# A change to a kernel

A Trainium2 kernel in raw Bass. Each change is traced through the code before it is run; then its result is given, and at the end why.

## The inputs

From the reference program:

~~~python
D_MODEL = 1024
BATCH = 1
SEQ = 1024
DEPTH = 1
CHUNK = 64
Q_BLOCK = 128
EPS = 1e-6
GLA_HEADS = 4
GLA_DK = 64
GLA_DV = 128
GLA_RANK = 16
GLA_TAU = 16.0
SB_HEADS = 8
SB_DH = 64
MEM_LEN = 256
MEM_HEADS = 4
MEM_DH = D_MODEL // MEM_HEADS
PEER_HEADS = 8
PEER_NKEYS = 128
PEER_N = PEER_NKEYS * PEER_NKEYS
PEER_DQ = 256
PEER_TOPK = 16
PEER_TOK_BLOCK = 128
GLA_QK = GLA_HEADS * GLA_DK
GLA_V = GLA_HEADS * GLA_DV
SB_W = SB_HEADS * SB_DH
MIX_W = GLA_V + SB_W
_SPLIT_SIZES = (GLA_QK, GLA_QK, GLA_V, GLA_V, GLA_RANK, SB_W, SB_W, SB_W)
IN_COLS = sum(_SPLIT_SIZES)
kernel_name = "hybrid_gla_stickbreak_peer_block"
_drawn_inputs = setup_inputs
def setup_inputs(seed: int = 0) -> dict:
    key = jax.random.key(seed)
    ks = jax.random.split(key, 24)
    nrm = jax.random.normal
    f32 = jnp.float32
    L, D = DEPTH, D_MODEL
    def gain(k, shape):
        return 1.0 + 0.02 * nrm(k, shape, f32)
    return {
        "x": nrm(ks[0], (BATCH, SEQ, D), f32),
        "mem": nrm(ks[1], (BATCH, MEM_LEN, D), f32),
        "g_mix": gain(ks[2], (L, D)),
        "w_in": nrm(ks[3], (L, D, IN_COLS), f32) * D ** -0.5,
        "w_alpha_up": nrm(ks[4], (L, GLA_RANK, GLA_QK), f32) * GLA_RANK ** -0.5,
        "b_alpha": 0.1 * nrm(ks[5], (L, GLA_QK), f32),
        "g_gla_out": gain(ks[6], (L, GLA_DV)),
        "w_out": nrm(ks[7], (L, MIX_W, D), f32) * MIX_W ** -0.5,
        "g_mem_q": gain(ks[8], (L, D)),
        "g_mem_kv": gain(ks[9], (L, D)),
        "w_mq": nrm(ks[10], (L, D, D), f32) * D ** -0.5,
        "w_mkv": nrm(ks[11], (L, D, 2 * D), f32) * D ** -0.5,
        "w_mo": nrm(ks[12], (L, D, D), f32) * D ** -0.5,
        "g_ffn": gain(ks[13], (L, D)),
        "w_pq": nrm(ks[14], (L, D, PEER_HEADS * PEER_DQ), f32) * D ** -0.5,
        "sub_keys": nrm(ks[15], (L, PEER_HEADS, 2, PEER_NKEYS, PEER_DQ // 2), f32) * (PEER_DQ // 2) ** -0.5,
        "peer_u": nrm(ks[16], (L, PEER_N, D), f32) * D ** -0.5,
        "peer_v": nrm(ks[17], (L, PEER_N, D), f32) * (PEER_HEADS * PEER_TOPK) ** -0.5,
        "g_final": gain(ks[18], (D,)),
    }
def setup_inputs(seed=0):
    import zlib
    import numpy as np
    out = dict(_drawn_inputs(seed))
    spreads = {}
    factors = {'g_mix': 2.894,
     'b_alpha': 3.241,
     'g_gla_out': 6.735,
     'g_mem_q': 8.0,
     'g_mem_kv': 8.0,
     'g_ffn': 64.0,
     'g_final': 8.446}
    for name, (base, spread) in spreads.items():
        noise = np.random.default_rng([zlib.crc32(name.encode()), seed]).standard_normal(out[name].shape)
        drawn = base * np.exp(spread * noise) if base else spread * noise
        out[name] = __import__('jax').numpy.asarray(drawn.astype(out[name].dtype))
    for name, factor in factors.items():
        out[name] = (out[name] * factor).astype(out[name].dtype)
    return out
~~~

## The kernel

This version passes the check below. Parts that the changes do not touch are left out, as marked.

~~~python
from contextlib import ExitStack
import concourse.bass as bass
from concourse import mybir
F32 = mybir.dt.float32
F32R = mybir.dt.float32r
U32 = mybir.dt.uint32
ALU = mybir.AluOpType
ACT = mybir.ActivationFunctionType
AX = mybir.AxisListType.X
ds = bass.ds
P = 128
SEQ = 1024
D = 1024
KT = D // P
NB = SEQ // P
HALF = 512
EPS = 1e-6
GLA_HEADS, GLA_DK, GLA_DV, RANK, TAU = 4, 64, 128, 16, 16.0
# ... lines 19 to 21 left out
SB_HEADS, SB_DH = 8, 64
MEM, MEM_HEADS, MEM_DH = 256, 4, 256
MB = MEM // P
PH, NKEYS, TOPK = 8, 128, 16
# ... lines 26 to 28 left out
T_VG, T_OG, T_VS, NTOK = 0, 1, 2, 3
class Chain:
    def __init__(self, eng, sem):
        self.eng, self.sem, self.n = eng, sem, 0
# ... lines 33 to 44 left out
        self.nc, self.ctx = nc, ctx
# ... lines 46 to 50 left out
    def sem(self, name):
        self.phase_sems.append(self.nc.alloc_semaphore(name=name))
        return self.phase_sems[-1]
    def end_phase(self):
        self.stale, self.phase_sems = self.phase_sems, []
        for s in self.stale:
            self.nc.release_semaphore(s)
        self.following = None
        self.phase += 1
# ... lines 60 to 64 left out
    def clear_stale(self, pool):
        for s in self.stale:
            pool.sem_clear(s)
        pool.sem_inc(self.cleared, 1)
# ... lines 69 to 77 left out
    def sb(self, name, shape, dt=F32, ctx=None, side=None):
        return (ctx or self.ctx).enter_context(self.nc.sbuf_tensor(name, shape, dt, side=side))
# ... lines 80 to 106 left out
def product(nc, out, w, x, start, stop):
    (wh, wl), (xh, xl) = w, x
    nc.tensor.matmul(out, wl, xh, start=start, stop=False)
    nc.tensor.matmul(out, wh, xl, start=False, stop=False)
    return nc.tensor.matmul(out, wh, xh, start=False, stop=stop)
def rstd_steps(link, nc, ms, v, t, y):
    for _ in range(2):
# ... lines 114 to 117 left out
def norm_phase(co, name, tok, nb, gain, place, rstd, loads=(), sums=None):
    nc = co.nc
    sem = lambda n: co.sem(f"{name}_{n}")
    landed = [sem(f"landed{i}") for i in range(len(loads))]
    sums_a, var_ready, guess_ready, rstd_ready = sem("sums_a"), sem("var_ready"), sem("guess_ready"), sem("rstd_ready")
    scaled, turned, gained, hi_ready, act_done, done = (sem("scaled"), sem("turned"), sem("gained"), sem("hi_ready"),
                                                        sem("act_done"), sem("done"))
    parted = sem("parted")
    per = nb // max(1, len(loads))
    S = 2
    with ExitStack() as cx:
        ms = sums or co.sb(f"{name}_ms", [P, nb], ctx=cx)
# ... lines 130 to 133 left out
        pt = [cx.enter_context(nc.psum_tensor(f"{name}_pt{j}", [P, KT, P], F32)) for j in range(S)]
        junk = [cx.enter_context(nc.psum_tensor(f"{name}_junk{j}", [P, D], F32)) for j in range(2)]
        block = cx.enter_context(nc.Block())
        @block.gpsimd
        def _(pool):
            co.clear_stale(pool)
        @block.sync
        def _(sp):
            for s, (dst, src) in zip(landed, loads):
                sp.dma_start(dst, src).then_inc(s, 16)
            co.fetch_upcoming(sp)
# ... lines 145 to 160 left out
            def part(b, s):
                if b == nb - 1:
                    co.high_of_next(act)
                act.wait_ge(gained, b + (1 + S))
                high(nc, place(b)[0], full[:, s, :, :]).then_inc(hi_ready, 1)
# ... lines 166 to 182 left out
            def take(b, s):
                dve.wait_ge(turned, b + (1 + S))
                dve.wait_ge(parted, b + 1)
                nc.vector.tensor_tensor(full[:, s, :, :], pt[s][:, :, :], gain(b).unsqueeze(2).broadcast_to([P, KT, P]),
                                        ALU.mult).then_inc(gained, 1)
            def part(b, s):
                if b == nb - 1:
                    co.low_of_next(dve)
                dve.wait_ge(hi_ready, b + 1)
                low(nc, place(b)[1], full[:, s, :, :], place(b)[0]).then_inc(parted, 1)
            in_turn(nb, take, part)
        @block.tensor
        def _(pe):
            pe.sem_inc(turned, S)
            for b in range(nb):
                s = b % S
                pe.wait_ge(scaled, b + 1)
                pe.wait_ge(gained, b + 1)
                for k in range(KT):
                    last = nc.tensor.transpose(pt[s][:, k, :], xs[:, s, k * P:(k + 1) * P], co.ident[:, :])
                last.then_inc(turned, 1)
    co.end_phase()
class Weights:
    def __init__(self, co, name, ctx, n, per, piece, raw_slots=4, U=4, side=None, split_slots=2, raw=None, later=False):
        self.co, self.n, self.per, self.piece, self.R, self.U = co, n, per, piece, raw_slots, U
        sem = lambda what: co.nc.alloc_semaphore(name=f"{name}_{what}")
        self.landed = [sem(f"landed{j}") for j in range(raw_slots)]
        self.hi_ready, self.ready, self.used = sem("hi_ready"), sem("ready"), sem("used")
# ... lines 211 to 215 left out
    def place(self, ctx, side=None):
        self.hi = self.co.sb(f"{self.name}_hi", [P, self.V, KT * P], F32R, ctx=ctx, side=side)
        self.lo = self.co.sb(f"{self.name}_lo", [P, self.V, KT * P], F32R, ctx=ctx, side=side)
    def ahead(self):
        self.co.upcoming = self.co.following = self
# ... lines 221 to 230 left out
        U, R, n = self.U, self.R, self.n
# ... lines 232 to 248 left out
    def turn(self, n, j):
        return (n - j) * (16 // self.R) + 16 * (j // self.R + 1)
    def lows(self, dve, n, j):
        dve.wait_ge(self.hi_ready, n + 1)
        low(self.co.nc, self.lo[:, j % self.V, :], self.raw[:, j % self.R, :], self.hi[:, j % self.V, :]).then_inc(self.ready, 1)
    def operand(self, j, cols):
        return self.hi[:, j % self.V, cols], self.lo[:, j % self.V, cols]
# ... lines 256 to 260 left out
    bank_full, bank_free = w.used, co.sem(f"{name}_bank_free")
    n_tiles, U = w.n, w.U
    with ExitStack() as cx:
        banks = [cx.enter_context(nc.psum_tensor(f"{name}_bank{j}", [P, HALF], F32)) for j in range(U * parts)]
        block = cx.enter_context(nc.Block())
        @block.gpsimd
        def _(pool):
            co.clear_stale(pool)
        @block.sync
        def _(sp):
            w.loads(sp)
            co.fetch_upcoming(sp)
# ... lines 273 to 285 left out
        def _(act):
            for n in range(w.pre, n_tiles):
                w.highs(act, n, n % U)
            co.high_of_next(act)
# ... lines 290 to 292 left out
            def empty(n, j):
                for h in range(parts):
                    dve.wait_ge(bank_full, parts * n + (2 * parts + h + 1))
                    nc.vector.tensor_copy(out(n, h).rearrange("p o t -> p (o t)"),
                                          banks[parts * j + h][:, 0:step]).then_inc(bank_free, 1)
# ... lines 298 to 305 left out
def token_gemm_phase(co, name, x, nb, w, evac, loads=(), squares=None):
    nc = co.nc
    w.begin()
    piece_done, bank_free = w.used, co.sem(f"{name}_bank_free")
    U = w.U
# ... lines 311 to 314 left out
        banks = [cx.enter_context(nc.psum_tensor(f"{name}_bank{j}", [P, HALF], F32)) for j in range(nb)]
# ... lines 316 to 319 left out
        block = cx.enter_context(nc.Block())
        @block.gpsimd
        def _(pool):
            co.clear_stale(pool)
        @block.sync
        def _(sp):
            def more():
                for dst, src in loads:
                    sp.dma_start(dst, src).then_inc(extra, 16)
            w.loads(sp, more)
            co.fetch_upcoming(sp)
# ... lines 331 to 373 left out
def normed_values_phase(co, xv, piece, gain, place, x, rstd, xs, w_raw, heads):
    nc = co.nc
    sem = lambda n: co.sem(f"values_{n}")
    PAIRS, KP = NB // 2, KT * P // HALF
    PIECES = KT // KP
    S, BANKS = 2, 4
# ... lines 380 to 382 left out
        sem(n) for n in ("squared_a", "squared_v", "sums_a", "var_ready", "logged", "guess_ready", "stepped",
                         "rstd_ready"))
    scaled, turned, gained, hi_ready, lo_ready = (sem(n) for n in ("scaled", "turned", "gained", "hi_ready", "lo_ready"))
    w_hi_ready, w_lo_ready, bank_full, bank_free = (sem(n) for n in ("w_hi_ready", "w_lo_ready", "bank_full", "bank_free"))
    tok = lambda b: co.H[:, b, :]
    pair = lambda p: slice(2 * p, 2 * p + 2)
    with ExitStack() as cx:
        ms, var, tmp = (co.sb(f"values_{n}", [P, NB], ctx=cx) for n in ("ms", "var", "tmp"))
        full = co.sb("values_full", [P, S, KT, P], ctx=cx)
        w_hi, w_lo = (co.sb(f"values_w_{n}", [P, PIECES, KT * P], F32R, ctx=cx) for n in ("hi", "lo"))
        junk_a, junk_v = (heads[:, 0, b:b + 2, :].rearrange("p b c -> p (b c)") for b in (NB - 4, NB - 2))
        pt = [cx.enter_context(nc.psum_tensor(f"values_pt{j}", [P, KT, P], F32)) for j in range(S)]
        banks = [cx.enter_context(nc.psum_tensor(f"values_bank{j}", [P, HALF], F32)) for j in range(BANKS)]
        block = cx.enter_context(nc.Block())
        @block.gpsimd
        def _(pool):
            co.clear_stale(pool)
# ... lines 400 to 433 left out
            def part(b):
                act.wait_ge(gained, b + 1)
                high(nc, place(b)[0], full[:, b % S, :, :]).then_inc(hi_ready, 1)
# ... lines 437 to 472 left out
            def take(b):
                if b >= S:
                    dve.wait_ge(lo_ready, b - S + 1)
                dve.wait_ge(turned, b + 1)
                nc.vector.tensor_tensor(full[:, b % S, :, :], pt[b % S][:, :, :],
                                        gain.unsqueeze(2).broadcast_to([P, KT, P]), ALU.mult).then_inc(gained, 1)
            def part(b):
                dve.wait_ge(hi_ready, b + 1)
                low(nc, place(b)[1], full[:, b % S, :, :], place(b)[0]).then_inc(lo_ready, 1)
            def empty(b):
                dve.wait_ge(bank_full, b + 1)
                nc.vector.tensor_copy(heads[:, 0, b, :], banks[b % BANKS][:, :]).then_inc(bank_free, 1)
# ... lines 485 to 515 left out
            def turn(b):
                pe.wait_ge(scaled, b + 1)
                if b >= S:
                    pe.wait_ge(gained, b - S + 1)
                for k in range(KT):
                    last = nc.tensor.transpose(pt[b % S][:, k, :], xs[:, b % S, k * P:(k + 1) * P], co.ident[:, :])
                last.then_inc(turned, 1)
# ... lines 523 to 547 left out
    def __init__(self, co, name, cx, tok, nb, gain, place, sums, rstd, S, per, xs=None, full=None):
        self.co, self.tok, self.nb, self.gain, self.place, self.S = co, tok, nb, gain, place, S
        self.sums, self.rstd, self.per = sums, rstd, per
# ... lines 551 to 556 left out
        self.pt = [cx.enter_context(co.nc.psum_tensor(f"{name}_pt{j}", [P, KT, P], F32)) for j in range(S)]
# ... lines 558 to 563 left out
        link = Chain(act, self.logged)
        link.n = g
# ... lines 566 to 570 left out
        link = Chain(dve, self.stepped)
        link.n = 8 * g
        dve.wait_ge(self.guess_ready, g + 1)
        of = self.group(g)
# ... lines 575 to 582 left out
    def turn(self, pe, b):
        pe.wait_ge(self.scaled, b + 1)
        if b >= self.S:
            pe.wait_ge(self.gained, b - self.S + 1)
        for k in range(KT):
            last = self.co.nc.tensor.transpose(self.pt[b % self.S][:, k, :], self.xs[:, b % self.S, k * P:(k + 1) * P],
                                               self.co.ident[:, :])
        last.then_inc(self.turned, 1)
    def take(self, dve, b):
        if b >= self.S:
            dve.wait_ge(self.lo_ready, b - self.S + 1)
        dve.wait_ge(self.turned, b + 1)
        self.co.nc.vector.tensor_tensor(self.full[:, b % self.S, :, :], self.pt[b % self.S][:, :, :],
                                        self.gain.unsqueeze(2).broadcast_to([P, KT, P]), ALU.mult).then_inc(self.gained, 1)
# ... lines 597 to 605 left out
    piece_done, bank_free = w.used, co.sem("mixout_bank_free")
    extra, squared, memory_summed = (co.sem(f"mixout_{n}") for n in ("extra", "squared", "memory_summed"))
    U = w.U
    KP = KT * P // HALF
    with ExitStack() as cx:
        banks = [cx.enter_context(nc.psum_tensor(f"mixout_bank{j}", [P, HALF], F32)) for j in range(nb)]
        junk = cx.enter_context(nc.psum_tensor("mixout_junk", [P, D], F32))
        norm = BlocksNorm(co, "memnorm", cx, lambda b: m_tok[:, b, :], MB, gain, m_place, sums[:, 0:MB], rstd, 1, MB)
        block = cx.enter_context(nc.Block())
        @block.gpsimd
        def _(pool):
            co.clear_stale(pool)
        @block.sync
        def _(sp):
            def more():
                for dst, src in loads:
                    sp.dma_start(dst, src).then_inc(extra, 16)
            w.loads(sp, more)
            co.fetch_upcoming(sp)
# ... lines 625 to 696 left out
    bank_full, bank_free = w.used, co.sem("memk_bank_free")
    U, nb, FIRST = w.U, NB // 2, 3
    with ExitStack() as cx:
        banks = [cx.enter_context(nc.psum_tensor(f"memk_bank{j}", [P, HALF], F32)) for j in range(U)]
        norm = BlocksNorm(co, "qnorm", cx, tok, nb, gain, place, sums, rstd, 2, nb, xs, full)
        block = cx.enter_context(nc.Block())
        @block.gpsimd
        def _(pool):
            co.clear_stale(pool)
        @block.sync
        def _(sp):
            w.loads(sp)
            co.fetch_upcoming(sp)
# ... lines 710 to 752 left out
def memory_out_phase(co, parts, nb, w, add, sums, gain, rstd, xs, full):
    nc = co.nc
    w.begin()
    piece_done, bank_free = w.used, co.sem("memout_bank_free")
    squared, summed = co.sem("memout_squared"), co.sem("memout_summed")
    U = w.U
    KP = KT * P // HALF
    tok = lambda b: co.H[:, b, :]
    place = lambda b: [x[:, :, b * P:(b + 1) * P] for x in parts]
    with ExitStack() as cx:
        junk = co.sb("memout_junk", [P, D], ctx=cx)
        banks = [cx.enter_context(nc.psum_tensor(f"memout_bank{j}", [P, HALF], F32)) for j in range(nb)]
        norm = BlocksNorm(co, "ffnnorm", cx, tok, nb, gain, place, sums, rstd, 2, 1, xs, full)
        block = cx.enter_context(nc.Block())
        @block.gpsimd
        def _(pool):
            co.clear_stale(pool)
        @block.sync
        def _(sp):
            w.loads(sp)
            co.fetch_upcoming(sp)
        @block.tensor
        def _(pe):
            def piece(b, n):
                for q in range(KP):
                    k = KP * (n % U) + q
                    last = product(nc, banks[b][:, :], [x[:, k, b * P:(b + 1) * P] for x in parts],
                                   w.operand(n, slice(q * HALF, (q + 1) * HALF)), k == 0, k == KT - 1)
                return last
# ... lines 782 to 815 left out
        def _(dve):
            def empty(c, b):
                dve.wait_ge(piece_done, 2 * nb + U * nb + (b + 1 if c else b + 1 - nb))
                add(c, b, banks[b]).then_inc(bank_free, 1)
# ... lines 820 to 838 left out
def gla_features_phase(co, act_t, w, feat, w_alr, w_up, b_alpha, decay):
    nc = co.nc
    sem = lambda n: co.sem(f"glafeat_{n}")
    w.begin()
    bank_full, bank_free = w.used, sem("bank_free")
    loaded, split, rank_full, rank_ready, gate_full, gate_ready, log_ready, reset_ready, done, act_done = (
        sem(n) for n in ("loaded", "split", "rank_full", "rank_ready", "gate_full", "gate_ready", "log_ready",
                         "reset_ready", "done", "act_done"))
    U = w.U
    blank = sem("blank")
    with ExitStack() as cx:
# ... lines 850 to 854 left out
        gate = co.sb("decay_gate", [P, 2, SEQ], ctx=cx)
# ... lines 856 to 859 left out
        banks = [cx.enter_context(nc.psum_tensor(f"glafeat_bank{j}", [P, HALF], F32)) for j in range(2 * U)]
        pr = cx.enter_context(nc.psum_tensor("decay_pr", [P, SEQ], F32))
        pg = cx.enter_context(nc.psum_tensor("decay_pg", [P, SEQ], F32))
        block = cx.enter_context(nc.Block())
        @block.sync
        def _(sp):
            sp.dma_start(wa, w_alr).then_inc(loaded, 16)
            sp.dma_start(ba[:, :], b_alpha).then_inc(loaded, 16)
            sp.wait_ge(blank, 2)
            for r in (0, LOW):
                sp.dma_start(wu[r:r + RANK, :], w_up).then_inc(loaded, 16)
            w.loads(sp)
            co.fetch_upcoming(sp)
        @block.gpsimd
        def _(pool):
            co.clear_stale(pool)
            pool.memset(wu[:, :], 0.0).then_inc(blank, 1)
            pool.memset(wr[:, :, :].bitcast(F32), 0.0).then_inc(blank, 1)
            pool.memset(keep[:, :], 1.0).then_inc(reset_ready, 1)
            pool.wait_ge(reset_ready, 1)
            pool.memset(keep[:, :].rearrange("p (c t) -> p c t", t=CHUNK)[:, :, 0:1], 0.0).then_inc(reset_ready, 1)
        @block.tensor
        def _(pe):
# ... lines 883 to 892 left out
            def gates(p):
                if p:
                    pe.wait_ge(gate_ready, p)
                else:
                    pe.wait_ge(rank_ready, 2)
                for h in range(2):
                    cols = slice(h * HALF, (h + 1) * HALF)
                    last = nc.tensor.matmul(pg[:, cols], wu[:, p * P:(p + 1) * P], rank_t[:, cols], start=True, stop=True)
                last.then_inc(gate_full, 1)
# ... lines 902 to 918 left out
        def _(act):
# ... lines 920 to 933 left out
            for h in range(2):
                act.wait_ge(rank_full, h + 1)
                nc.scalar.activation(rank_t[:, h * HALF:(h + 1) * HALF], pr[0:WIDE, h * HALF:(h + 1) * HALF],
                                     ACT.Copy).then_inc(rank_ready, 1)
# ... lines 938 to 943 left out
        def _(dve):
            link = Chain(dve, done)
            def empty(n):
                for h in range(2):
                    dve.wait_ge(bank_full, 2 * n + 2 * 2 + h + 1)
                    nc.vector.tensor_copy(feat[:, n, h * HALF:(h + 1) * HALF], banks[2 * (n % U) + h][:, :]).then_inc(bank_free, 1)
            def add(p):
                dve.wait_ge(gate_full, p + 1)
                nc.vector.tensor_scalar(gate[:, p, :], pg[:, :], ba[:, p:p + 1], None, ALU.add).then_inc(gate_ready, 1)
# ... lines 953 to 975 left out
def gla_phase(co, feat, tok, decay, act_t, w, out):
    nc = co.nc
    sem = lambda n: co.sem(f"gla_{n}")
    args, exps, operands, values = sem("args"), sem("exps"), sem("operands"), sem("values")
    scores, turned, turned_sb, masked = sem("scores"), sem("turned"), sem("turned_sb"), sem("masked")
# ... lines 981 to 986 left out
    with ExitStack() as cx:
# ... lines 988 to 1007 left out
        block = cx.enter_context(nc.Block())
# ... lines 1009 to 1011 left out
        def _(sp):
            w.loads(sp)
            co.fetch_upcoming(sp)
        @block.gpsimd
        def _(pool):
# ... lines 1017 to 1023 left out
            def value(b, s):
                pool.tensor_copy(vb[:, s, :], tok[:, T_VG, ds(b, 1), :].rearrange("p o c -> p (o c)")).then_inc(values, 1)
# ... lines 1026 to 1032 left out
        def _(dve):
            link = Chain(dve, done)
            def empty(n, h):
                dve.wait_ge(half_full, HALVES * n + (2 * HALVES + h + 1))
                nc.vector.tensor_copy(out[:, ds(n, 1), h * HALF:(h + 1) * HALF].rearrange("p o t -> p (o t)"),
                                      half_bank[:, :]).then_inc(half_free, 1)
            def operand(b, s):
# ... lines 1040 to 1042 left out
                nc.vector.tensor_tensor(eq[:, :, :].rearrange("p a (u s) -> p a u s", s=SUB), mid,
                                        mid[:, :, :, SUB // 2 - 1:SUB // 2].broadcast_to([P, 2, P // SUB, SUB]),
                                        ALU.subtract).then_inc(args, 1)
# ... lines 1046 to 1053 left out
                nc.vector.tensor_tensor(ed[:, :, :].rearrange("p a (c t) -> p a c t", c=NC),
                                        row[:, :, :, CHUNK - 1:CHUNK].broadcast_to([P, 2, NC, CHUNK]), row,
                                        ALU.subtract).then_inc(args, 1)
# ... lines 1057 to 1099 left out
        def _(act):
            def operand(b, s):
# ... lines 1102 to 1104 left out
                nc.scalar.activation(eq[:, :, :], eq[:, :, :], ACT.Exp, scale=1 / TAU).then_inc(exps, 1)
                nc.scalar.activation(ei[:, :, :], blk(decay, b), ACT.Exp, scale=1 / TAU).then_inc(exps, 1)
                act.wait_ge(args, 3 * b + 2)
                ekf = ek[:, :, :, :, :].rearrange("p a c u s -> p (a c u s)")
                nc.scalar.activation(ekf, ekf, ACT.Exp, scale=1 / TAU).then_inc(exps, 1)
                act.wait_ge(args, 3 * b + 3)
                row = blk(decay, b).rearrange("p a (c t) -> p a c t", c=NC)
                nc.scalar.activation(end[:, s, :, :], row[:, :, :, CHUNK - 1], ACT.Exp, scale=1 / TAU).then_inc(act_done, 1)
                act.wait_ge(act_done, b + 1)
                nc.scalar.activation(ed[:, :, :], ed[:, :, :], ACT.Exp, scale=1 / TAU).then_inc(exps, 1)
            def attend(b, s):
                act.wait_ge(turned, b + 1)
                nc.scalar.activation(kt[:, s, :], pk[:, :], ACT.Copy).then_inc(turned_sb, 1)
                act.wait_ge(o_full, b + 1)
                ov = tok[:, T_VG, ds(b, 1), :].rearrange("p o (a h e) -> p (o a) h e", a=2, h=2)
                for h in range(2):
                    nc.scalar.activation(ov[:, :, h, :], po[h][:, :, :], ACT.Copy).then_inc(o_free, 1)
# ... lines 1122 to 1124 left out
        def _(pe):
            def half(n, s, h):
                pe.wait_ge(w.ready, n + 1)
# ... lines 1128 to 1135 left out
            for b in range(NB):
# ... lines 1137 to 1151 left out
                last.then_inc(turned, 1)
                half(b, s, 1)
                pe.wait_ge(masked, b + 1)
                pe.wait_ge(values, b + 1)
                pe.wait_ge(o_free, 2 * b + 2)
                for h in range(2):
                    for a in range(2):
                        nc.tensor.matmul(po[h][:, a, :], at[:, s, 2 * a + h, :],
                                         vb[:, s, (2 * a + h) * GLA_DV:(2 * a + h + 1) * GLA_DV],
                                         start=(a == 0), stop=False, skip_group_check=True)
                for c in range(NC):
                    rows = slice(c * CHUNK, (c + 1) * CHUNK)
                    if c and b + 1 < NB:
                        half(b + 1, 1 - s, 0)
                    wait_alone(co, pe, state_ready, 2 * b + c + 1)
                    for h in range(2):
                        feats = slice(h * CHUNK, (h + 1) * CHUNK)
                        for a in range(2):
                            last = nc.tensor.matmul(po[h][rows, a, :], qi[feats, s, a, rows], state[feats, c, a, :],
                                                    start=False, stop=(c == NC - 1), skip_group_check=True)
                    if c == NC - 1:
                        last.then_inc(o_full, 1)
                    if c == 0:
                        wait_alone(co, pe, turned_sb, b + 1)
                    for h in range(2):
                        feats = slice(h * CHUNK, (h + 1) * CHUNK)
                        for a in range(2):
                            hd = 2 * a + h
                            last = nc.tensor.matmul(pst[c][feats, a, :], kt[rows, s, hd * GLA_DK:(hd + 1) * GLA_DK],
# ... lines 1181 to 1198 stand in the diff
            co.clear_stale(pool)
        @block.sync
        def _(sp):
            w.loads(sp, lambda: sp.dma_start(gain[:, :], g_gla).then_inc(loaded, 16))
# ... lines 1203 to 1220 stand in the diff
            link = Chain(act, act_done)
            for n in range(w.n):
                w.highs(act, n, n % U)
                if n == 1:
# ... lines 1225 to 1248 stand in the diff
            link(nc.vector.tensor_reduce(ms, sq[:, :, :].rearrange("p b (h e) -> p (b h) e", e=GLA_DV), AX, ALU.add))
            nc.vector.tensor_scalar(var, ms, 1.0 / GLA_DV, EPS, ALU.mult, ALU.add).then_inc(var_ready, 1)
# ... lines 1251 to 1301 stand in the diff
    sem = lambda n: co.sem(f"stick_{n}")
    z_full, logs, sp_ready, sp_masked, carry_ready, r_full, a_ready, a_masked, pv_done, o_free = (
        sem(n) for n in ("z_full", "logs", "sp_ready", "sp_masked", "carry_ready", "r_full", "a_ready",
                         "a_masked", "pv_done", "o_free"))
    q_ready, act_done, hi_ready = sem("q_ready"), sem("act_done"), sem("hi_ready")
    zeroed, v_parked, q_parked, shifted, columns, w_ready, w_parked = (
        sem(n) for n in ("zeroed", "v_parked", "q_parked", "shifted", "columns", "w_ready", "w_parked"))
    park_v, park_q, park_w = park
    QB = HALF // P
    S = 6
# ... lines 1312 to 1320 left out
    before = [max([n for n in range(m) if same(n, m)], default=None) for m in range(N)]
# ... lines 1322 to 1325 left out
    with ExitStack() as cx:
# ... lines 1327 to 1334 left out
        block = cx.enter_context(nc.Block())
# ... lines 1336 to 1370 left out
        def _(act):
            link = Chain(act, act_done)
            act.preload_act_table_set(LN_EXP)
            def queries(pr):
                nc.scalar.activation(feat[:, pr, 0:HALF], feat[:, pr, 0:HALF], ACT.Copy, scale=SB_DH ** -0.5).then_inc(q_ready, 1)
# ... lines 1376 to 1397 left out
        def _(dve):
            for i in range(M + 5):
                n = 2 * (i - 4) + 1
                if 0 <= n < N and tile(n)[1] == 0:
                    pr = tile(n)[0]
                    dve.wait_ge(pv_done, n + 1)
                    hi, lo = (x[:, GLA_HEADS + pr, 0:HALF] for x in mix_t)
                    nc.vector.tensor_copy(hi, po[pr % LANES][:, :]).then_inc(hi_ready, 1)
                    dve.wait_ge(hi_ready, pr + 1)
                    low(nc, lo, po[pr % LANES][:, :], hi).then_inc(o_free, 1)
# ... lines 1408 to 1429 left out
                if i in DIFF:
                    b = 2 * DIFF[i]
                    dve.wait_ge(shifted, 16)
                    nc.vector.tensor_tensor(v_last[:, b:b + 2, :], v_last[:, b:b + 2, :], v[:, b:b + 2, :],
                                            ALU.subtract).then_inc(w_ready, 1)
# ... lines 1435 to 1476 left out
def memory_attention_phase(co, q_t, nb, k_t, v, place):
    nc = co.nc
    sem = lambda n: co.sem(f"mem_{n}")
    s_full, max_ready, probs, normed, turned, turned_sb, o_full, o_taken = (
        sem(n) for n in ("s_full", "max_ready", "probs", "normed", "turned", "turned_sb", "o_full", "o_taken"))
    done = sem("done")
    scale = MEM_DH ** -0.5
    HD = MEM_DH // P
    with ExitStack() as cx:
# ... lines 1486 to 1489 left out
        pt = cx.enter_context(nc.psum_tensor("mem_pt", [P, MEM_HEADS * MB, P], F32))
        po = cx.enter_context(nc.psum_tensor("mem_po", [P, KT, P], F32))
        block = cx.enter_context(nc.Block())
        @block.gpsimd
        def _(pool):
            co.clear_stale(pool)
# ... lines 1496 to 1499 left out
        def _(act):
            def exps(b, s):
                act.wait_ge(max_ready, b + 1)
                for h in range(MEM_HEADS):
                    nc.scalar.activation(pr[:, s, h, :], ps[s][:, h, :], ACT.Exp, bias=stat[:, s, 1, h:h + 1],
                                         scale=scale, accum_out=stat[:, s, 2, h:h + 1]).then_inc(probs, 1)
            def body(b, s, more):
                act.wait_ge(turned, b + 1)
                nc.scalar.activation(prt[:, :, :], pt[:, :, :], ACT.Copy).then_inc(turned_sb, 1)
# ... lines 1509 to 1515 left out
        def _(pe):
# ... lines 1517 to 1525 left out
            def body(b, s, more):
# ... lines 1527 to 1530 left out
                last.then_inc(turned, 1)
# ... lines 1532 to 1546 left out
        def _(sp):
            co.fetch_upcoming(sp)
        @block.vector
        def _(dve):
# ... lines 1551 to 1563 left out
            def body(b, s, more):
# ... lines 1565 to 1570 left out
                hi, lo = place(b)
# ... lines 1572 to 1580 left out
class Choice:
    Q = 4
    LOWEST = -3.0e38
    SIGNALS = ("s_ready", "best_ready", "exp_ready", "index_ready", "gate_ready")
    def __init__(self, co, ctx):
        self.nc = co.nc
        sb = lambda n, shape, dt=F32: co.sb(f"choice_{n}", shape, dt, ctx=ctx, side="right")
# ... lines 1588 to 1601 left out
        self.gate = sb("gate", [P, self.Q, TOPK])
        self.small = sb("small", [P, 3, self.Q])
# ... lines 1604 to 1609 left out
    def select(self, dve, put, have, g, q, i2, s_ready, best_ready, exp_ready, index_ready, gate_ready):
        nc = self.nc
        S = [self.s_in[:, i2, c, :] for c in range(2)]
        R = [self.s_rest[:, c, :] for c in range(2)]
        lo, hi = slice(0, 8), slice(8, 16)
# ... lines 1615 to 1700 left out
def key_scores_phase(co, act_t, w, sub_keys, scores, choice, ring, uv, gf, g_ffn, z, park_kv):
# ... lines 1702 to 1711 left out
    s_ready, best_ready, exp_ready, index_ready, gate_ready = (sem(n) for n in Choice.SIGNALS)
# ... lines 1713 to 1723 left out
        def _(pool):
            co.clear_stale(pool)
            pool.iota(choice.iota[:, :], pattern=[[1, TOPK]], base=0, channel_multiplier=0,
                      allow_small_or_imprecise_dtypes=True).then_inc(iota_ready, 1)
            pool.wait_ge(kv_parked, 16)
            for k in range(KT):
                pool.tensor_tensor(z[:, k, :], xh[:, k, :].bitcast(F32), xl[:, k, :].bitcast(F32), ALU.add).then_inc(z_ready, 1)
            pool.wait_ge(index_ready, 1)
            for R in range(ring.EARLY):
                ring.gather(pool, R, choice.index[:, 0, R:R + 1], uv)
        @block.sync
        def _(sp):
            def more():
                sp.dma_start(sk[:, :, :], sub_keys[:, 0:NT, :]).then_inc(keys_landed, 16)
                sp.dma_start(park_kv.rearrange("p (k t) -> p k t", t=HALF), z[:, :, :]).then_inc(kv_parked, 16)
            w.loads(sp, more)
            sp.dma_start(gf[:, :], g_ffn.broadcast_to([P, D])).then_inc(gain_landed, 16)
            sp.wait_ge(gain_landed, 16)
# ... lines 1742 to 1776 left out
            def take(n, j):
                act.wait_ge(q_full, n + (1 + S))
                act.wait_ge(s_full, n + 1)
                nc.scalar.activation(qt[:, j % S, :], pq[j % S][:, :], ACT.Copy).then_inc(q_sb, 1)
# ... lines 1781 to 1793 left out
            def take(n, j):
                dve.wait_ge(s_full, n + (1 + S))
                nc.vector.tensor_copy(scores[:, 0:HB, ds(n, 1), :].rearrange("p b o c -> p (b o) c"),
                                      pss[j % S][:, :, :]).then_inc(s_taken, 1)
# ... lines 1798 to 1877 left out
def expert_phase(co, choice, ring, scores, rstd, uv, gf, g_final, out, k_t, v_m, z_b, mix_b, w_out, w_mq, w_mo, w_pq,
# ... lines 1879 to 1917 left out
    with ExitStack() as cx:
# ... lines 1919 to 1929 left out
        side_ps = cx.enter_context(nc.psum_tensor("expert_side", [P, 4, HALF], F32))
# ... lines 1931 to 1957 left out
        def turn(u):
            pr, h, b = u // 8, u // 4 % 2, u % 4
            return pr, slice(h * SB_DH, (h + 1) * SB_DH), b, HALF + (b + 1) * P
# ... lines 1961 to 2236 left out
        def _(act):
# ... lines 2238 to 2255 left out
            def later(R):
# ... lines 2257 to 2262 left out
                if R in at.tanh:
# ... lines 2264 to 2268 left out
                    nc.scalar.activation(probs[u % 2][:, 0:ended], z_ps[:, 0:ended], ACT.Tanh,
                                         scale=0.5 * SB_DH ** -0.5).then_inc(tanh_ready, 1)
# ... lines 2271 to 2296 left out
                ms, var, tmp = (b_stat[:, j, :] for j in range(3))
# ... lines 2298 to 2322 left out
            def body(b, odd, more, last):
                for h in range(PH):
# ... lines 2325 to 2327 left out
                    for r in range(TOPK):
# ... lines 2329 to 2340 left out
                        link(nc.scalar.activation(wt[:, s, 1, r:r + 1], wt[:, s, 0, r:r + 1], ACT.Copy,
                                                  scale=gate[:, q, r:r + 1]))
# ... lines 2343 to 2352 left out
        def _(pe):
            def unit(i, j):
# ... lines 2355 to 2373 left out
                n, half = divmod(i - (at.K0 if i >= at.K0 else at.Q0), 2)
# ... lines 2375 to 2384 left out
            def later(R):
# ... lines 2386 to 2528 left out
def program(nc, a, out):
    with ExitStack() as ctx:
# ... lines 2531 to 2535 left out
        rstd = co.sb("rstd", [P, NB])
# ... lines 2537 to 2543 left out
        def by_tokens(*parts):
            per = parts[0][0].shape[2] // P
            return lambda k, b: [x[:, k, b % per * P:(b % per + 1) * P] for x in parts[b // per]]
# ... lines 2547 to 2552 left out
        gl = ctx.enter_context(nc.semaphore("gl"))
        with nc.Block() as block:
            @block.gpsimd
            def _(pool):
                pool.memset(co.ident[:, :], 0.0).then_inc(prep, 1)
                pool.memset(negone[:, :], -1.0).then_inc(prep, 1)
                pool.memset(negtri[:, :], -1.0).then_inc(prep, 1)
                pool.wait_ge(prep, 3)
                pool.affine_select(out=negtri[:, :], in_=negtri[:, :], compare_op=ALU.is_ge, fill=0.0,
                                   base=0, pattern=[[-1, P]], channel_multiplier=1).then_inc(prep, 1)
                pool.affine_select(out=co.ident[:, :], in_=co.ident[:, :], compare_op=ALU.not_equal, fill=1.0,
                                   base=0, pattern=[[-1, P]], channel_multiplier=1).then_inc(prep, 1)
            @block.sync
            def _(sp):
                sp.dma_start(gains[:, :, :], a['gains'][:, :, :]).then_inc(gl, 16)
                sp.wait_ge(gl, 16)
# ... lines 2569 to 2576 left out
        kv, kx = ctx.enter_context(ExitStack()), ctx.enter_context(ExitStack())
        with mix:
            x_t = halves("x_t", SEQ, mix)
            with ExitStack() as cx:
                heads = co.sb("heads", [P, 1, NB, HALF], ctx=cx)
                with ExitStack() as gl:
                    feat = co.sb("feat", [P, F_QS, SEQ], ctx=gl)
                    decay = co.sb("decay", [P, 2, SEQ], ctx=gl)
                    with ExitStack() as fx:
                        w_feat = pieces("feat_w", F_QS, HS, a['w_feat'][0:F_QS], fx, raw_slots=2, U=2)
                        w_feat.ahead()
                        values_piece = lambda m: a['w_tok'][m:m + 1].rearrange("o p c -> p (o c)")
                        normed_values_phase(co, xv, values_piece, gains[:, 0, :], by_block(x_t), by_tokens(x_t), rstd[:, :],
                                            decay[:, :, :], feat[:, :, :], heads)
# ... lines 2591 to 2599 stand in the diff
                mix_b = ctx.enter_context(nc.sbuf_tensor("mix_b", [P, KT, HALF], F32, side="right"))
                with ExitStack() as nrm:
# ... lines 2602 to 2609 stand in the diff
            def add(c, b, bank):
                h = co.H[:, b, ds(c * HALF, HALF)]
                return nc.vector.tensor_tensor(h, h, bank[:, :], ALU.add)
            w_out = pieces("out_w", KT, NB // 2, a['w_out'], mix, raw_slots=2)
            m_t = [co.sb(f"m_t_{part}", [P, KT, MEM], F32R, ctx=kv, side="right") for part in ("hi", "lo")]
            w_mk = pieces("mk_w", KT, 1, a['w_mk'], kx, raw_slots=2, side="right").ahead()
            mixer_out_phase(co, by_tokens(x_t), NB // 2, w_out, add, loads[0:2] + more, lambda b: co.H[:, b, :], m_tok, sums_q,
                            gains[:, 2, :], by_block(m_t), rstd[:, 0:MB])
        z_b = co.sb("z_b", [P, KT, HALF])
        k_t = z_b[:, 0:4, :].rearrange("p k t -> p (k t)").rearrange("p (k m) -> p k m", m=MEM)
        v_m = z_b[:, 4:8, :].rearrange("p k t -> p (k t)").rearrange("p (b d) -> p b d", d=D)
        with ExitStack() as mem:
            y_t = halves("y_t", HALF, mem)
            w_pq = pieces("pq_w", PH, 1, a['w_pq'], mem, raw_slots=2)
            with ExitStack() as cx:
                q_a = co.sb("q_a", [P, KT, HALF], ctx=cx)
                with kv:
                    w_mv = pieces("mv_w", KT, MB, a['w_mv'], kv, raw_slots=2,
                                  raw=q_a[:, 4:8, :].rearrange("p (r a) t -> p r (a t)", r=2)).ahead()
                    with kx:
                        memory_keys_phase(co, by_half(MEM, m_t), w_mk, lambda n: k_t[:, n, :], lambda b: co.H[:, b, :],
                                          sums_q[:, MB:MB + NB // 2], gains[:, 1, :], by_block(y_t), rstd[:, MB:MB + NB // 2],
# ... lines 2632 to 2696 left out
~~~

## The check

Each version is built for the chip and then run in the instruction-level simulator with its race detector on. The run must end, and the outputs must be finite and agree with the reference within bounds. A version can fail by a data race, a semaphore race, a deadlock, NaN or inf, wrong values, a read of memory that it has not written, or a refusal by the build. The simulator fills memory that was never written with NaN and refuses most reads of bytes that still belong to an earlier tile.

## Change 1, to the kernel above

~~~diff
--- before.py
+++ after.py
@@ -1181,18 +1181,22 @@
                                                     vb[rows, s, hd * GLA_DV:(hd + 1) * GLA_DV], start=True, stop=True)
                     last.then_inc(sums, 1)
     co.end_phase()
-def mixer_tokens_phase(co, x, w, heads, tok, sq, ms, small, gain, g_gla):
+def mixer_tokens_phase(co, x, w, heads, tok, sq, ms, small, gain, g_gla, mix_t, mix_b):
     nc = co.nc
     sem = lambda n: co.sem(f"mixtok_{n}")
     w.begin()
     piece_done, bank_free = w.used, sem("bank_free")
     var_ready, guess_ready, gate_ready, done, act_done, loaded = (
         sem(n) for n in ("var_ready", "guess_ready", "gate_ready", "done", "act_done", "loaded"))
+    gated, turned, hi_ready, lo_ready, values_full, values_taken = (
+        sem(n) for n in ("gated", "turned", "hi_ready", "lo_ready", "values_full", "values_taken"))
     U = w.U
+    S = NB // 2
     _, var, tmp, rstd = (small[:, j, :] for j in range(4))
     gate = tok[:, T_OG - 1, :, :]
     with ExitStack() as cx:
         banks = [cx.enter_context(nc.psum_tensor(f"mixtok_bank{b}", [P, HALF], F32)) for b in range(NB)]
+        pt = [banks[S + j][:, :].rearrange("p (h t) -> p h t", t=P) for j in range(S)]
         block = cx.enter_context(nc.Block())
         @block.gpsimd
         def _(pool):
@@ -1203,18 +1207,40 @@
             sp.wait_ge(loaded, 16)
         @block.tensor
         def _(pe):
+            def piece(bank, b, j):
+                for q in range(2):
+                    k = 2 * j + q
+                    last = product(nc, bank, x(k, b), w.operand(j, slice(q * HALF, (q + 1) * HALF)), k == 0, k == KT - 1)
+                return last
+            def values(b):
+                if b < S:
+                    pe.wait_ge(bank_free, NB + b + 1)
+                else:
+                    pe.wait_ge(values_taken, b - S + 1)
+                for j in range(U):
+                    if b == 0:
+                        pe.wait_ge(w.ready, U + j + 1)
+                    last = piece(banks[b % S][:, :], b, j)
+                last.then_inc(values_full, 1)
+            def turn(b):
+                pe.wait_ge(gated, GLA_HEADS * (b + 1))
+                if b < S:
+                    pe.wait_ge(bank_free, NB + S + b + 1)
+                else:
+                    pe.wait_ge(lo_ready, b - S + 1)
+                for h in range(GLA_HEADS):
+                    last = nc.tensor.transpose(pt[b % S][:, h, :], heads[:, 0, b, h * P:(h + 1) * P], co.ident[:, :])
+                last.then_inc(turned, 1)
             pe.sem_inc(piece_done, 2 * NB)
-            for n in range(w.n):
-                c, j = divmod(n, U)
-                pe.wait_ge(w.ready, n + 1)
+            for j in range(U):
+                pe.wait_ge(w.ready, j + 1)
                 for b in range(NB):
-                    if j == 0:
-                        pe.wait_ge(bank_free, NB * c + b + 1)
-                    for q in range(2):
-                        k = 2 * j + q
-                        last = product(nc, banks[b][:, :], x(k, b), w.operand(j, slice(q * HALF, (q + 1) * HALF)),
-                                       k == 0, k == KT - 1)
-                    last.then_inc(piece_done, 1)
+                    piece(banks[b][:, :], b, j).then_inc(piece_done, 1)
+            for b in range(NB):
+                values(b)
+                if b:
+                    turn(b - 1)
+            turn(NB - 1)
         @block.scalar
         def _(act):
             act.preload_act_table_set(LN_EXP)
@@ -1225,24 +1251,36 @@
                     act.wait_ge(var_ready, 1)
                     link(nc.scalar.activation(tmp, var, ACT.Ln))
                     nc.scalar.activation(rstd, tmp, ACT.Exp, scale=-0.5).then_inc(guess_ready, 1)
-                if n >= U:
-                    for b in (2 * (n - U), 2 * (n - U) + 1):
-                        act.wait_ge(bank_free, NB + b + 1)
-                        nc.scalar.activation(gate[:, b, :], gate[:, b, :], ACT.Silu).then_inc(gate_ready, 1)
+            for b in range(NB):
+                act.wait_ge(bank_free, NB + b + 1)
+                nc.scalar.activation(gate[:, b, :], gate[:, b, :], ACT.Silu).then_inc(gate_ready, 1)
+            act.wait_ge(loaded, 16)
+            for b in range(NB):
+                act.wait_ge(turned, b + 1)
+                half, c = divmod(b, NB // 2)
+                nc.scalar.activation((mix_t[0], mix_b)[half][:, 0:GLA_HEADS, c * P:(c + 1) * P], pt[b % S], ACT.Copy,
+                                     scale=gain[:, 0:1]).then_inc(hi_ready, 1)
         @block.vector
         def _(dve):
             link = Chain(dve, done)
             dve.sem_inc(bank_free, NB)
-            def empty(c):
-                for b in range(NB):
-                    dve.wait_ge(piece_done, U * NB * c + (NB * (U + 1) + b + 1))
-                    nc.vector.tensor_copy(tok[:, c, b, :], banks[b][:, :]).then_inc(bank_free, 1)
-            def gated(b):
+            def empty(b):
+                dve.wait_ge(piece_done, U * NB + NB + b + 1)
+                nc.vector.tensor_copy(tok[:, T_OG - 1, b, :], banks[b][:, :]).then_inc(bank_free, 1)
+            def take(b):
+                dve.wait_ge(values_full, b + 1)
+                nc.vector.tensor_copy(tok[:, T_VS - 1, b, :], banks[b % S][:, :]).then_inc(values_taken, 1)
+            def gates(b):
                 dve.wait_ge(gate_ready, b + 1)
                 for h in range(GLA_HEADS):
                     oh = heads[:, 0, b, h * GLA_DV:(h + 1) * GLA_DV]
-                    link(nc.vector.scalar_tensor_tensor(oh, oh, rstd[:, b * GLA_HEADS + h:b * GLA_HEADS + h + 1],
-                                                        gate[:, b, h * GLA_DV:(h + 1) * GLA_DV], ALU.mult, ALU.mult))
+                    nc.vector.scalar_tensor_tensor(oh, oh, rstd[:, b * GLA_HEADS + h:b * GLA_HEADS + h + 1],
+                                                   gate[:, b, h * GLA_DV:(h + 1) * GLA_DV], ALU.mult, ALU.mult).then_inc(gated, 1)
+            def part(b):
+                dve.wait_ge(hi_ready, b + 1)
+                hi, lo = (y[:, 0:GLA_HEADS, b * P:(b + 1) * P] for y in mix_t)
+                nc.vector.scalar_tensor_tensor(lo, pt[b % S], gain[:, 0:1], hi.bitcast(F32),
+                                               ALU.mult, ALU.subtract).then_inc(lo_ready, 1)
             w.lows(dve, 0, 0)
             o = heads[:, 0, :, :]
             link(nc.vector.tensor_tensor(sq[:, :, :], o, o, ALU.mult))
@@ -1251,51 +1289,18 @@
             w.lows(dve, 1, 1)
             dve.wait_ge(guess_ready, 1)
             rstd_steps(link, nc, ms, var, tmp, rstd)
-            w.lows(dve, 2, 2)
-            w.lows(dve, 3, 3)
-            w.lows(dve, 4, 0)
-            empty(0)
-            for n in range(U + 1, 2 * U):
+            for n in range(2, w.n - 1):
                 w.lows(dve, n, n % U)
-                for b in (2 * (n - U - 1), 2 * (n - U - 1) + 1):
-                    gated(b)
-            for b in (NB - 2, NB - 1):
-                gated(b)
-            empty(1)
-    co.end_phase()
-def gla_norm_phase(co, heads, gain, mix_t, mix_b):
-    nc = co.nc
-    sem = lambda n: co.sem(f"glanorm_{n}")
-    turned, free, hi_ready = sem("turned"), sem("free"), sem("hi_ready")
-    S = 4
-    with ExitStack() as cx:
-        pt = [cx.enter_context(nc.psum_tensor(f"glanorm_pt{j}", [P, GLA_HEADS, P], F32)) for j in range(S)]
-        block = cx.enter_context(nc.Block())
-        @block.gpsimd
-        def _(pool):
-            co.clear_stale(pool)
-        @block.vector
-        def _(dve):
-            for b in range(NB // 2):
-                dve.wait_ge(hi_ready, b + 1)
-                hi, lo = (x[:, 0:GLA_HEADS, b * P:(b + 1) * P] for x in mix_t)
-                nc.vector.scalar_tensor_tensor(lo, pt[b % S][:, :, :], gain[:, 0:1],
-                                               hi.bitcast(F32), ALU.mult, ALU.subtract).then_inc(free, 1)
-        @block.tensor
-        def _(pe):
             for b in range(NB):
-                if b >= S:
-                    pe.wait_ge(free, b - S + 1)
-                for h in range(GLA_HEADS):
-                    last = nc.tensor.transpose(pt[b % S][:, h, :], heads[:, 0, b, h * P:(h + 1) * P], co.ident[:, :])
-                last.then_inc(turned, 1)
-        @block.scalar
-        def _(act):
+                empty(b)
+            w.lows(dve, w.n - 1, U - 1)
             for b in range(NB):
-                act.wait_ge(turned, b + 1)
-                half, c = divmod(b, NB // 2)
-                nc.scalar.activation((mix_t[0], mix_b)[half][:, 0:GLA_HEADS, c * P:(c + 1) * P], pt[b % S][:, :, :], ACT.Copy,
-                                     scale=gain[:, 0:1]).then_inc(hi_ready, 1)
+                gates(b)
+                if b:
+                    take(b - 1)
+                if 2 <= b < S + 2:
+                    part(b - 2)
+            take(NB - 1)
     co.end_phase()
 def stick_phase(co, feat, tok, spare, mix_t, negtri, negone, park, vcol):
     nc = co.nc
@@ -2591,9 +2596,9 @@
                         w_stick = pieces("stick_w", NFEAT - F_QS, HS, a['w_feat'][F_QS:NFEAT], gl, raw_slots=2, U=2,
                                          side="right").ahead()
                         gla_features_phase(co, x_t, w_feat, feat, a['w_alr'], a['w_up'], a['b_alpha'], decay)
-                    tok_raw = gl.enter_context(nc.sbuf_tensor("tok_w_raw", [P, 2, KT * P], F32, side="right"))
+                    tok_raw = co.sb("tok_w_raw", [P, 2, KT * P], ctx=gl)
                     w_tok = pieces("tok_w", 4 * (NTOK - 1), NB, a['w_tok'][4:4 * NTOK], gl, raw_slots=2, raw=tok_raw[:, :, :],
-                                   later=True)
+                                   split_slots=4, later=True)
                     co.upcoming = w_tok
                     gla_phase(co, feat, heads, decay, x_t, w_stick, co.H)
                 tok = co.sb("tok", [P, NTOK - 1, NB, HALF], ctx=cx)
@@ -2602,8 +2607,8 @@
                     small = co.sb("heads_small", [P, 4, NB * GLA_HEADS], ctx=nrm)
                     g_gla = co.sb("heads_gain", [P, 1], ctx=nrm)
                     w_tok.place(nrm)
-                    mixer_tokens_phase(co, by_tokens(x_t), w_tok, heads, tok, mix_b[:, :, :], small[:, 0, :], small, g_gla, a['g_gla'])
-                    gla_norm_phase(co, heads, g_gla, x_t, mix_b)
+                    mixer_tokens_phase(co, by_tokens(x_t), w_tok, heads, tok, mix_b[:, :, :], small[:, 0, :], small, g_gla, a['g_gla'],
+                                       x_t, mix_b)
                 stick_phase(co, co.H, tok, heads[:, 0, :, :], x_t, negtri, negone, park[0:3], vcol)
             m_tok = kv.enter_context(nc.sbuf_tensor("m_tok", [P, MB, D], F32, side="right"))
             more = [(m_tok[:, :, :], a['mem'].rearrange("(b p) d -> p b d", p=P))]
~~~

### Trace

1. The hunks in order:
- The `mixer_tokens_phase` signature gains `mix_t, mix_b`. Six semaphores are added, with `S = 4`. `pt` becomes a view of `banks[4..7]`.
- PE: the four gate-projection pieces run piece-outer over 8 banks. `values(b)` then runs block-outer on banks 0..3, interleaved with `turn(b)` transposes into banks 4..7.
- ACT: all `highs` come first, then eight Silu, then eight scaled copies into `mix_t[0]` or `mix_b`.
- DVE: `empty`, `take`, `gates` and `part` replace the old `empty` and `gated`. `lows` is reordered.
- `gla_norm_phase` and its call go.
- `tok_raw` moves from the right side to the left, still in `gl`. `w_tok` gets `split_slots=4`.

2. Weight slots. `w.n` = 4*(NTOK-1) = 8 and U = 4. `operand(j)` indexes `j % self.V`; with four slots, pieces 0..3 and then 4..7 sit in slots 0..3. `values` waits `w.ready` at U+j+1 = 5..8 and reads `w.operand(j, ...)`, j = 0..3, which holds pieces 4..7. The indices agree.

3. Does `w.used` rise far enough? PE adds 16 at the start, and pieces 0..3 add 8 each, giving 48. `values` adds nothing. Piece 7 refills slot 3, whose reader is piece 3, so the true need is 16+32 = 48, which is reached. Piece 4 needs 24. The wait inside `highs` is among the left-out lines. A wait counted for two slots would ask 16+8*6 = 64 at piece 7 and hang. `split_slots` is, however, already a parameter, and the printed indexing goes by `V`. Nothing printed shows a wrong count.

4. Opening phase. PE piece j waits `w.ready` j+1, with no bank wait; the banks are fresh after the block boundary. DVE runs lows 0, the squares, `var_ready`, lows 1, the rstd steps and lows 2..6. ACT runs highs 0, highs 1, Ln/Exp behind `var_ready`, then highs 2..7. Lows 4..6 depend on pieces 0..2, which need only lows 0..2. `empty(b)` waits 32+8+b+1 = 41+b. The base before piece 3 is 16+24 = 40, so block b of piece 3 gives exactly 41+b. Lows 7 follows the empties and needs piece 3 finished, which no later DVE work blocks.

5. Silu and gates. `bank_free` starts at 8 and `empty(b)` brings it to 9+b; ACT waits `NB + b + 1` = 9+b. `gates(b)` waits `gate_ready` b+1 and gives four `gated`, to 4(b+1), which is what `turn(b)` awaits. Dropping `link` leaves each write with its own increment; the four heads are disjoint, and `rstd` comes out of the chained `rstd_steps`.

6. Can the interleave lock? PE order: v0, v1, t0, v2, t1, v3, t2, v4, t3, v5, t4, v6, t5, v7, t6, t7. DVE order: g0, g1, k0, g2, k1, p0, g3, k2, p1, g4, k3, p2, g5, k4, p3, g6, k5, g7, k6, k7 (k = take, p = part).
- v4 needs k0, which needs v0 and g1: met.
- p0 needs ACT copy 0, hence t0, after v1 and g0: met.
- k3 needs v3, behind t1 (g1): met. p2 needs t2 (g2), behind v3: met.
- k4 needs v4, behind t2. p3 needs t3, behind v4 and g3: met.
- k5 needs v5 (k1). k6 needs v6 (k2), behind t4, which needs p0 and g4: met.
- k7 needs v7 (k3), behind t5 (p1, g5). t6 needs p2, t7 needs p3 and g7: met.
ACT does its eight Silu before any copy, and these depend only on the empties. No cycle remains.

7. PSUM sharing. v0 waits `bank_free` 9, so bank 0 is emptied. t0 waits `NB + S + b + 1` = 13, so bank 4 is emptied. v4 waits `values_taken` 1. t4 waits `lo_ready` 1, and `part(0)` itself waited `hi_ready` 1, so both readers of bank 4 are finished. ACT and DVE reads of one `pt` bank are also separated by `hi_ready`. Eight one-bank tensors fill the eight banks exactly, and `pt` adds none.

8. Does the copy into `x_t` overwrite an operand still needed? `x(k, b)` reads `x_t` columns b*128 onward, because `per` is 8. ACT writes columns c*128 for b = 0..3, k rows 0..3. Only v(b) reads those columns in the second half, and t(b) is issued after v(b+1). The Trainium skill states in its TensorE page that matmuls complete in program order, so `turned` b+1 implies v(b) has read its operands. `part(b)` writes the low half later still. For b = 4..7 the target is `mix_b`, so columns 4..7 of `x_t` stay intact for v4..v7.

9. `mix_b` is also `sq`. `sq` is read by the `link`ed reduce before any `gates`; the first `mix_b` write is copy 4, behind `gated`. Ordered.

10. `tok_raw` placement. After `heads`, the left stack holds `feat` (F_QS tiles of 4 KiB), `decay` 8 KiB and `tok_raw` 8 KiB. GLA q and k make four tiles, so `feat` is 16 KiB and `tok_raw` covers +24..+32 KiB. `tok` is 2*8*512*4 = 32 KiB and now starts at +0, so `tok[:, 1, 4:8, :]` lies over the raw weights. Is that written while raw is live? Only `take(4..7)` writes it. `take(4)` follows lows 7 on DVE, waits `values_full` 5, and PE's v0 waited `w.ready` 8. All highs, lows and landings are over by then. `tok[:, 0]` lies on `feat` and `decay`, dead after `gl`. Reads of raw find bytes the loads wrote, since nothing writes that half of `tok` earlier.

11. Space. hi and lo at four slots are 32 KiB, 16 more than before. `x_t` 64, `co.H` 32, `heads` 16, `tok` 32, `mix_b` 16 and these make 192 KiB plus small tensors, against about 208 in the Trainium skill's SBUF page. The GLA phase total is unchanged by the side switch.

12. Gain and operands. ACT waits `loaded` 16 before reading `gain`; DVE's `part` comes behind `hi_ready`, hence behind it. `scalar_tensor_tensor` has one PSUM tensor input, and transposes are fp32 into fp32. The removed phase's waits (`turned`, `free`, `hi_ready`) reappear as `turned`, `lo_ready`, `hi_ready`. Its `clear_stale` goes together with its `end_phase`.

13. Weighing: no fault was met in the printed lines. The riskiest new access is `take(4..7)` over the raw weights, closed by lows 7 preceding it on DVE and `pe.wait_ge(w.ready, U + j + 1)`. Next is the `x_t` overwrite, closed by `turned` following v(b). The remaining doubt is the unseen `highs` count for four slots and the allocator's exact layout. The forecast is a pass.

Verdict before the run: it passes the check (chance of passing: 83 in 100).

### Result

The version passed the check. It also gave the right result on a Trainium2 chip.

## Why change 1 passed

A near version failed with a data race:

~~~text
RaceCondition: Single-core race (core 0)
WRITE(tok_w_lo) without proper synchronization with prior op WRITE(tok_w_raw) that updates tok_w_landed0 to 48, but this WRITE only waited on tok_w_landed0 >= 32. The prior op is SDMA packets on HWDGE queue of SP (qSPDynamicHW) engines 0,1,2,3,4,5,6,7,8,9,10,11,12,13,14,15 (#30 on engine 0).
Prior Instruction I-2644 :  SP DMACopy wait:S[tok_w_ready]>=3 out=[dt.float32@tok_w_raw_set:[[2048, 128], [1, 1024]]] in=[dt.float32@in_w_tok_set+1048576:[[1024, 128], [1, 1024]]] queue=qSPDynamicHW mode=Copy oob_is_err=True cce_op=AluOpType.bypass single_packet=False ant_dge_precooked=True  update:S[tok_w_landed0]+=16
[cut]
~~~

From that version to this one:

~~~diff
--- before.py
+++ after.py
@@ -2597,5 +2597,5 @@
                                          side="right").ahead()
                         gla_features_phase(co, x_t, w_feat, feat, a['w_alr'], a['w_up'], a['b_alpha'], decay)
-                    tok_raw = gl.enter_context(nc.sbuf_tensor("tok_w_raw", [P, 2, KT * P], F32, side="right"))
+                    tok_raw = co.sb("tok_w_raw", [P, 2, KT * P], ctx=gl)
                     w_tok = pieces("tok_w", 4 * (NTOK - 1), NB, a['w_tok'][4:4 * NTOK], gl, raw_slots=2, raw=tok_raw[:, :, :],
                                    split_slots=4, later=True)
~~~

The easiest place to break was the raw weight buffer. `tok_raw` lives in `gl`, so its bytes are handed out again while DMAs are still filling it.

The near version kept `side="right"`. Its run reports that a write of `tok_w_lo` had waited for `tok_w_landed0` 32 only, while a DMA into `tok_w_raw` raises that semaphore to 48. That DMA waits `tok_w_ready` 3 and reloads raw slot 0 with piece 4. The two tensors shared bytes, likely because `split_slots=4` made hi and lo grow from the left into the right-hand raw buffer. The write is likely lows 3 into the last lo slot, since lows 2 is what lets the DMA start. Nothing orders that write against a load of piece 4.

`co.sb("tok_w_raw", [P, 2, KT * P], ctx=gl)` puts the buffer on the left. On the layout the trace derives, it lies under `tok[:, 1, 4:8, :]`, which only `take(4..7)` writes. `take` waits `values_full`. PE's first `values` waited `pe.wait_ge(w.ready, U + j + 1)` up to 8, so all eight pieces had landed and been split.

The rule, that a write over a DMA's destination needs that DMA to have completed, which its full count shows, comes from the message and the DMA page.

The trace in hindsight. Step 10 decided it: it asked what later lies over the raw weights and closed that with `w.ready` 8. It did not ask what the four-slot lo would have met on the right side. One statement in it is false: "`tok[:, 0]` lies on `feat` and `decay`". By its own sizes `tok[:, 0]` is 16 KiB, exactly `feat`; `decay`, at +16 to +24 KiB, lies under `tok[:, 1, 0:4, :]`. Both are dead by then, so the finding stands.

Step 10's offsets rest on the left-out `F_QS` and the allocator; step 3 left the wait in `highs` open. The pass settles that no hang or race arises from these in the simulator, and the separate chip run gave the right result.

To carry over. When a weight pipeline gets more split slots while its raw buffer's scope ends before the last loads land, work out which later tensors take those bytes, and check that each write to those bytes waits for the last load and split that use them.
